# Order of the gpsimd queue in delta_prompt: decay-gate adds, system stores and output stores in each pipeline trip

A Trainium2 kernel in raw Bass, reviewed for correctness before it was run.

## The reference

~~~python
import jax, jax.numpy as jnp
from jax import lax
import numpy as np
D_MODEL = 1024
BATCH = 1
SEQ = 2048
DEPTH = 1
DEC_BATCH = 8
DEC_SEQ = 8
PAST_LEN = 1024
PAGE_SIZE = 128
DILATED_GROUPS = ((128, 1), (512, 4), (2048, 16))
N_GROUPS = 3
HEADS_PER_GROUP = 4
HEAD_DIM_A = 64
N_HEADS_A = N_GROUPS * HEADS_PER_GROUP
WIDTH_A = N_HEADS_A * HEAD_DIM_A
STEPS_BACK = 128
A_BLOCK = 128
N_HEADS_B = 6
HEAD_DIM_B = 128
WIDTH_B = N_HEADS_B * HEAD_DIM_B
CONV_WIDTH = 4
CONV_DIM = 3 * WIDTH_B
GDN_CHUNK = 64
COL_QA = 0
COL_KA = COL_QA + WIDTH_A
COL_VA = COL_KA + WIDTH_A
COL_ZA = COL_VA + WIDTH_A
COL_QKVB = COL_ZA + WIDTH_A
COL_ZB = COL_QKVB + CONV_DIM
COL_AB = COL_ZB + WIDTH_B
COL_BB = COL_AB + N_HEADS_B
COL_GA = COL_BB + N_HEADS_B
COL_GB = COL_GA + D_MODEL
IN_WIDTH = COL_GB + D_MODEL
DEEPNORM_ALPHA = (2 * DEPTH) ** 0.25
DEEPNORM_BETA = (8 * DEPTH) ** -0.25
LN_EPS = 1e-5
RMS_EPS = 1e-6
kernel_name = 'dilated_swa_gated_deltanet_hybrid_step'
def alibi_slopes():
    i = jnp.arange(1, N_HEADS_A + 1, dtype=jnp.float32)
    return jnp.exp2(-8.0 * i / N_HEADS_A).reshape(N_GROUPS, HEADS_PER_GROUP)
def layer_norm(x, g, b):
    xf = x.astype(jnp.float32)
    mu = xf.mean(-1, keepdims=True)
    var = jnp.mean(jnp.square(xf - mu), -1, keepdims=True)
    return ((xf - mu) * lax.rsqrt(var + LN_EPS) * g.astype(jnp.float32) + b.astype(jnp.float32)).astype(x.dtype)
def l2norm(x):
    return x * lax.rsqrt(jnp.sum(jnp.square(x), -1, keepdims=True) + RMS_EPS)
def softmax_with_lse(s):
    m = s.max(-1, keepdims=True)
    p = jnp.exp(s - m)
    den = p.sum(-1, keepdims=True)
    return p / den, (m + jnp.log(den))[..., 0]
def dilated_group_prompt(q, k, v, dilation, slopes):
    B, S, H, dh = q.shape
    L = S // dilation
    nblk = -(-L // A_BLOCK)
    Lp = nblk * A_BLOCK
    def to_sub(t):
        t = t.reshape(B, L, dilation, H, dh).transpose(0, 2, 1, 3, 4)
        t = jnp.pad(t, ((0, 0), (0, 0), (0, Lp - L), (0, 0), (0, 0)))
        return t.reshape(B, dilation, nblk, A_BLOCK, H, dh)
    def with_prev(t):
        prev = jnp.pad(t[:, :, :-1], ((0, 0), (0, 0), (1, 0), (0, 0), (0, 0), (0, 0)))
        return jnp.concatenate([prev, t], axis=3)
    qs = to_sub(q)
    kk = with_prev(to_sub(k))
    vv = with_prev(to_sub(v))
    s = jnp.einsum('brnqhd,brnkhd->brnhqk', qs, kk, preferred_element_type=jnp.float32) * (dh ** -0.5)
    qi = jnp.arange(A_BLOCK)[:, None]
    kj = jnp.arange(2 * A_BLOCK)[None, :]
    steps = A_BLOCK + qi - kj
    blk = jnp.arange(nblk)[:, None, None]
    valid = (steps >= 0) & (steps <= STEPS_BACK) & (blk * A_BLOCK + kj - A_BLOCK >= 0)
    s = s - slopes[:, None, None] * (steps * dilation).astype(jnp.float32)
    s = jnp.where(valid[:, None], s, -jnp.inf)
    p, lse = softmax_with_lse(s)
    o = jnp.einsum('brnhqk,brnkhd->brnqhd', p, vv.astype(jnp.float32))
    o = o.reshape(B, dilation, Lp, H, dh)[:, :, :L].transpose(0, 2, 1, 3, 4).reshape(B, S, H, dh)
    lse = lse.transpose(0, 1, 2, 4, 3).reshape(B, dilation, Lp, H)[:, :, :L]
    lse = lse.transpose(0, 2, 1, 3).reshape(B, S, H)
    return o.astype(q.dtype), lse
def dilated_group_sample(q, k, v, kv_buf, dilation, slopes):
    B, T, H, dh = q.shape
    Lb = kv_buf.shape[1]
    steps = jnp.arange(STEPS_BACK + 1)
    idx = Lb + jnp.arange(T)[:, None] - steps[None, :] * dilation
    valid = idx >= 0
    new_kv = jnp.stack([k, v], axis=2)
    from_buf = jnp.take(kv_buf, jnp.clip(idx, 0, Lb - 1), axis=1).astype(k.dtype)
    from_new = jnp.take(new_kv, jnp.clip(idx - Lb, 0, T - 1), axis=1)
    kvg = jnp.where((idx < Lb)[None, :, :, None, None, None], from_buf, from_new)
    s = jnp.einsum('bthd,btjhd->bhtj', q, kvg[:, :, :, 0], preferred_element_type=jnp.float32) * (dh ** -0.5)
    s = s - slopes[:, None, None] * (steps * dilation).astype(jnp.float32)
    s = jnp.where(valid, s, -jnp.inf)
    p, lse = softmax_with_lse(s)
    o = jnp.einsum('bhtj,btjhd->bthd', p, kvg[:, :, :, 1].astype(jnp.float32))
    return o.astype(q.dtype), lse.transpose(0, 2, 1), new_kv
def combine_groups(outs, lses):
    alpha = jax.nn.softmax(jnp.stack(lses, 0), axis=0)
    o = jnp.stack(outs, 0) * alpha[..., None].astype(outs[0].dtype)
    G, B, T, H, dh = o.shape
    return o.transpose(1, 2, 0, 3, 4).reshape(B, T, G * H * dh)
def short_conv(u, buf, w):
    T = u.shape[1]
    ext = jnp.concatenate([buf.astype(u.dtype), u], axis=1)
    out = ext[:, 0:T] * w[0]
    for i in range(1, CONV_WIDTH):
        out = out + ext[:, i:i + T] * w[i]
    return jax.nn.silu(out), ext[:, T:]
def gated_delta_rule(q, k, v, g, beta, S0):
    B, T, H, dk = q.shape
    dv = v.shape[-1]
    C = GDN_CHUNK
    n = -(-T // C)
    pad = n * C - T
    def chunks(t):
        t = jnp.pad(t, ((0, 0), (0, pad)) + ((0, 0),) * (t.ndim - 2))
        t = t.reshape((B, n, C) + t.shape[2:])
        return jnp.moveaxis(jnp.moveaxis(t, 3, 2), 1, 0)
    qc, kc, vc, gc, bc = chunks(q), chunks(k), chunks(v), chunks(g), chunks(beta)
    G = jnp.cumsum(gc, axis=-1)
    causal = jnp.tril(jnp.ones((C, C), dtype=bool))
    strict = jnp.tril(jnp.ones((C, C), dtype=bool), -1)
    dmask = jnp.exp(jnp.where(causal, G[..., :, None] - G[..., None, :], -jnp.inf))
    kb = kc * bc[..., None]
    lower = jnp.where(strict, jnp.einsum('...ik,...jk->...ij', kb, kc) * dmask, 0.0)
    rhs = jnp.concatenate([vc * bc[..., None], kb * jnp.exp(G)[..., None]], axis=-1)
    sol = lax.linalg.triangular_solve(jnp.eye(C, dtype=jnp.float32) + lower, rhs, left_side=True, lower=True)
    u, w = sol[..., :dv], sol[..., dv:]
    intra = jnp.einsum('...ik,...jk->...ij', qc, kc) * dmask
    def step(S, xs):
        q_i, k_i, u_i, w_i, G_i, a_i = xs
        v_new = u_i - jnp.einsum('bhck,bhkv->bhcv', w_i, S)
        o = jnp.einsum('bhck,bhkv->bhcv', q_i * jnp.exp(G_i)[..., None], S) + jnp.einsum('bhij,bhjv->bhiv', a_i, v_new)
        g_last = G_i[..., -1]
        S = S * jnp.exp(g_last)[..., None, None] + jnp.einsum(
            'bhck,bhcv->bhkv', k_i * jnp.exp(g_last[..., None] - G_i)[..., None], v_new)
        return S, o
    S, o = lax.scan(step, S0, (qc, kc, u, w, G, intra))
    o = jnp.moveaxis(jnp.moveaxis(o, 0, 1), 2, 3).reshape(B, n * C, H, dv)[:, :T]
    return o, S
def trunk_layer(x, c, w_ada, b_ada, w_in, conv_w, a_log, dt_bias, gdn_norm, w_out_a, w_out_b, w_o, ln_g, ln_b,
                conv_buf, gdn_state, win_bufs):
    B, T, _ = x.shape
    f32 = jnp.float32
    shift, scale, gate = jnp.split((jax.nn.silu(c) @ w_ada + b_ada)[:, None, :], 3, axis=-1)
    h = x * (1 + scale) + shift
    proj = h @ w_in
    head_shape = (B, T, N_GROUPS, HEADS_PER_GROUP, HEAD_DIM_A)
    qa = proj[..., COL_QA:COL_KA].reshape(head_shape)
    ka = proj[..., COL_KA:COL_VA].reshape(head_shape)
    va = proj[..., COL_VA:COL_ZA].reshape(head_shape)
    slopes = alibi_slopes()
    outs, lses, new_kv = [], [], []
    for gi, (window, dil) in enumerate(DILATED_GROUPS):
        if win_bufs is None:
            o, lse = dilated_group_prompt(qa[:, :, gi], ka[:, :, gi], va[:, :, gi], dil, slopes[gi])
            keep = min(window, T)
            new_kv.append(jnp.stack([ka[:, T - keep:, gi], va[:, T - keep:, gi]], axis=2))
        else:
            o, lse, kv = dilated_group_sample(qa[:, :, gi], ka[:, :, gi], va[:, :, gi], win_bufs[gi], dil, slopes[gi])
            new_kv.append(kv)
        outs.append(o)
        lses.append(lse)
    att_a = combine_groups(outs, lses)
    branch_a = (att_a * jax.nn.silu(proj[..., COL_ZA:COL_QKVB])) @ w_out_a
    qkv, new_conv = short_conv(proj[..., COL_QKVB:COL_ZB], conv_buf, conv_w)
    qkv = qkv.astype(f32).reshape(B, T, 3, N_HEADS_B, HEAD_DIM_B)
    qb = l2norm(qkv[:, :, 0]) * (HEAD_DIM_B ** -0.5)
    kb = l2norm(qkv[:, :, 1])
    vb = qkv[:, :, 2]
    g = -jnp.exp(a_log.astype(f32)) * jax.nn.softplus(proj[..., COL_AB:COL_BB].astype(f32) + dt_bias.astype(f32))
    beta = jax.nn.sigmoid(proj[..., COL_BB:COL_GA].astype(f32))
    o_b, S_new = gated_delta_rule(qb, kb, vb, g, beta, gdn_state.astype(f32))
    o_b = o_b * lax.rsqrt(jnp.mean(jnp.square(o_b), -1, keepdims=True) + RMS_EPS) * gdn_norm.astype(f32)
    o_b = o_b.reshape(B, T, WIDTH_B).astype(x.dtype)
    branch_b = (o_b * jax.nn.silu(proj[..., COL_ZB:COL_AB])) @ w_out_b
    merged = jax.nn.sigmoid(proj[..., COL_GA:COL_GB]) * branch_a + jax.nn.sigmoid(proj[..., COL_GB:]) * branch_b
    out = merged @ w_o
    x_new = layer_norm(DEEPNORM_ALPHA * x + gate * out, ln_g, ln_b)
    return x_new, new_kv, new_conv, S_new
def setup_inputs(seed: int = 0) -> dict:
    key = jax.random.key(seed)
    ks = jax.random.split(key, 21)
    f32 = jnp.float32
    nrm = lambda k, shape, s: jax.random.normal(k, shape, f32) * s
    win_len = [min(w, PAST_LEN) for (w, _) in DILATED_GROUPS]
    win_shape = lambda L: (DEPTH, DEC_BATCH, L, 2, HEADS_PER_GROUP, HEAD_DIM_A)
    dt = jnp.exp(jax.random.uniform(ks[14], (DEPTH, N_HEADS_B), f32, np.log(1e-3), np.log(1e-1)))
    return {
        'x_prompt': nrm(ks[0], (BATCH, SEQ, D_MODEL), 1.0),
        'x_sample': nrm(ks[1], (DEC_BATCH, DEC_SEQ, D_MODEL), 1.0),
        'c_prompt': nrm(ks[2], (BATCH, D_MODEL), 1.0),
        'c_sample': nrm(ks[3], (DEC_BATCH, D_MODEL), 1.0),
        'cache_win1': nrm(ks[4], win_shape(win_len[0]), 1.0),
        'cache_win2': nrm(ks[5], win_shape(win_len[1]), 1.0),
        'cache_win3': nrm(ks[6], win_shape(win_len[2]), 1.0),
        'state_gdn': nrm(ks[7], (DEPTH, DEC_BATCH, N_HEADS_B, HEAD_DIM_B, HEAD_DIM_B), 0.2),
        'state_conv': nrm(ks[8], (DEPTH, DEC_BATCH, CONV_WIDTH - 1, CONV_DIM), 1.0),
        'w_ada': nrm(ks[9], (DEPTH, D_MODEL, 3 * D_MODEL), 0.5 * D_MODEL ** -0.5),
        'b_ada': nrm(ks[10], (DEPTH, 3 * D_MODEL), 0.01),
        'w_in': nrm(ks[11], (DEPTH, D_MODEL, IN_WIDTH), D_MODEL ** -0.5),
        'conv_w': nrm(ks[12], (DEPTH, CONV_WIDTH, CONV_DIM), CONV_WIDTH ** -0.5),
        'a_log': jnp.log(jax.random.uniform(ks[13], (DEPTH, N_HEADS_B), f32, 1.0, 16.0)),
        'dt_bias': dt + jnp.log(-jnp.expm1(-dt)),
        'gdn_norm': 1.0 + nrm(ks[15], (DEPTH, HEAD_DIM_B), 0.02),
        'w_out_a': nrm(ks[16], (DEPTH, WIDTH_A, D_MODEL), WIDTH_A ** -0.5),
        'w_out_b': nrm(ks[17], (DEPTH, WIDTH_B, D_MODEL), WIDTH_B ** -0.5),
        'w_o': nrm(ks[18], (DEPTH, D_MODEL, D_MODEL), DEEPNORM_BETA * D_MODEL ** -0.5),
        'ln_g': 1.0 + nrm(ks[19], (DEPTH, D_MODEL), 0.02),
        'ln_b': nrm(ks[20], (DEPTH, D_MODEL), 0.02),
    }
def reference(x_prompt, x_sample, c_prompt, c_sample, cache_win1, cache_win2, cache_win3, state_gdn, state_conv,
              w_ada, b_ada, w_in, conv_w, a_log, dt_bias, gdn_norm, w_out_a, w_out_b, w_o, ln_g, ln_b):
    win_caches = (cache_win1, cache_win2, cache_win3)
    xp, xs = x_prompt, x_sample
    n_p = xp.shape[0]
    zero_conv = jnp.zeros((n_p, CONV_WIDTH - 1, CONV_DIM), x_prompt.dtype)
    zero_state = jnp.zeros((n_p, N_HEADS_B, HEAD_DIM_B, HEAD_DIM_B), jnp.float32)
    acc_p = [[] for _ in range(N_GROUPS + 2)]
    acc_s = [[] for _ in range(N_GROUPS + 2)]
    for l in range(DEPTH):
        lw = (w_ada[l], b_ada[l], w_in[l], conv_w[l], a_log[l], dt_bias[l], gdn_norm[l],
              w_out_a[l], w_out_b[l], w_o[l], ln_g[l], ln_b[l])
        xp, kv_p, cv_p, s_p = trunk_layer(xp, c_prompt, *lw, zero_conv, zero_state, None)
        xs, kv_s, cv_s, s_s = trunk_layer(xs, c_sample, *lw, state_conv[l], state_gdn[l],
                                          (cache_win1[l], cache_win2[l], cache_win3[l]))
        for i, a in enumerate(list(kv_p) + [s_p.astype(x_prompt.dtype), cv_p]):
            acc_p[i].append(a)
        for i, a in enumerate(list(kv_s) + [s_s.astype(state_gdn.dtype), cv_s]):
            acc_s[i].append(a)
    win1_prompt, win2_prompt, win3_prompt, gdn_prompt, conv_prompt = [jnp.stack(a) for a in acc_p]
    win1_sample, win2_sample, win3_sample, gdn_sample, conv_sample = [jnp.stack(a) for a in acc_s]
    return (xp, xs, win1_prompt, win2_prompt, win3_prompt, gdn_prompt, conv_prompt,
            win1_sample, win2_sample, win3_sample, gdn_sample, conv_sample)
_drawn_inputs = setup_inputs
def setup_inputs(seed=0):
    import zlib
    import numpy as np
    out = dict(_drawn_inputs(seed))
    spreads = {}
    factors = {'cache_win1': 8.0,
     'cache_win2': 8.0,
     'cache_win3': 8.0,
     'gdn_norm': 8.0,
     'w_out_a': 4.192,
     'ln_g': 2.839,
     'ln_b': 2.949}
    for name, (base, spread) in spreads.items():
        noise = np.random.default_rng([zlib.crc32(name.encode()), seed]).standard_normal(out[name].shape)
        drawn = base * np.exp(spread * noise) if base else spread * noise
        out[name] = __import__('jax').numpy.asarray(drawn.astype(out[name].dtype))
    for name, factor in factors.items():
        out[name] = (out[name] * factor).astype(out[name].dtype)
    return out
~~~

## The kernel before

This version passed the check below.

Parts that the change does not touch are left out, as marked.

~~~python
from contextlib import ExitStack
import numpy as np
import concourse.bass as bass
from concourse import mybir
F32 = mybir.dt.float32
F32R = mybir.dt.float32r
ALU = mybir.AluOpType
ACT = mybir.ActivationFunctionType
AX = mybir.AxisListType
P = 128
D = 1024
KT = D // P
SEQ = 2048
NSEQ, TS = 8, 8
SAMP = NSEQ * TS
NT = SEQ + SAMP
NC = 1 + NSEQ
GROUPS = ((128, 1), (512, 4), (2048, 16))
NG = len(GROUPS)
HPG, DH = 4, 64
GW = HPG * DH
WA = NG * GW
NHB, DB = 6, 128
WB = NHB * DB
CONV = 3 * WB
TAPS = 4
PAST = tuple(min(w, 1024) for w, _ in GROUPS)
SEEN = [[p for p in range(n) if any((n + e - p) % d == 0 for e in range(TS))] for n, (_, d) in zip(PAST, GROUPS)]
KEPT = tuple(len(p) for p in SEEN)
ALPHA = 2.0 ** 0.25
LN_EPS = 1e-5
RMS_EPS = 1e-6
NBLK = SEQ // P
SUB = 32
T_CONV, T_Q, T_K, T_ZA, T_ZB, T_G = CONV // P, WA // P, WA // P, WA // P, WB // P, 2 * D // P
NAB = 2 * NHB
VW = GW + NAB
VSLOTS = 4
SIDE = TAPS + NSEQ * (TAPS - 1)
EXT = TAPS - 1 + TS
U_PRE = TAPS - 1
BLOCKS = ((512, 128, 1), (1, 512, 4), (4, 1, 16))
# ... lines 43 to 51 left out
KH = KT // 2
PT = SEQ // 2
HT = PT // 2
SS = SAMP // 2
HS = NSEQ // 2
CUT = (HT + SS) // 2
WIDE = HT + SS
UNITS = (((0, HT),), ((0, CUT), (CUT, CUT)))
SPAN = (PT, PT + SAMP)
N_CONV, N_QK = T_CONV // 2, NHB
KINDS = (("conv", T_CONV), ("q", T_Q), ("k", T_K), ("z", T_ZA + T_ZB), ("g", T_G))
KIND = [name for name, n in KINDS for _ in range(n // 2)]
BASE = {name: KIND.index(name) for name, _ in KINDS}
NPAIR = len(KIND)
LIGHT = list(range(N_CONV, NPAIR))
ORDER = [p for two in zip(range(N_CONV), LIGHT) for p in two] + LIGHT[N_CONV:]
AHEAD = {"11": (0, 4), "12": (1, 6), "22": (2, 0), "s1": (3, 1), "s2": (4, 2), "s4": (6, 5), "s3": (5, 3), "21": (3, 5)}
FORMS = ("11", "12", "s1", "s2", "22", "s4", "s3")
S_PRE, S_SAMP = TAPS - 1, TAPS - 1 + PT
S_W = S_SAMP + NSEQ * EXT
def modulate_and_project(nc, t, sc, ab, g_last, head):
    with ExitStack() as ctx:
        sb = lambda name, shape, dt=F32, where=ctx: where.enter_context(nc.sbuf_tensor(name, shape, dt))
# ... lines 75 to 78 left out
        LOW = (6, 4, 5, 1, 0, 2, 3)
# ... lines 80 to 114 left out
        bank = [ctx.enter_context(nc.psum_tensor(f"ps_f{b}", [P, 512], F32)) for b in range(8)]
        SETS, D_BANK, N_BANK = (bank[0:3], bank[3:6]), bank[6], bank[7]
        V_BANKS = SETS[1]
# ... lines 118 to 121 left out
        READ = [(s, m) for s in range(2) for m in ("11", "12", "21", "22")] + [(0, "21v")]
        ALL = [(s, m) for s in range(2) for m in FORMS] + [(0, "21v"), (1, "21")]
# ... lines 124 to 138 left out
        NQ = 2 * NPAIR
# ... lines 140 to 155 left out
        VB = [(s, g, b) for s in range(2) for g in range(NG) for b in range(8 * s, 8 * s + 8 + s)]
# ... lines 157 to 169 left out
        READY = (None, None, T1, T2, N4, None, T3)
# ... lines 171 to 236 left out
        def _(pe):
# ... lines 238 to 273 left out
            def feature(q, u):
                U = units(q - 1) + u
# ... lines 276 to 336 left out
        def _(act):
# ... lines 338 to 366 left out
            def copy_out(q, u, which):
                U = units(q - 1) + u
# ... lines 369 to 515 left out
        def _(dve):
# ... lines 517 to 580 left out
            def add(q, u, h, j):
                s = of_pass(q)
                U = units(q - 1) + u
# ... lines 584 to 834 left out
NSTAT = 2 * HPG
PAIR = 2 * DH
NP_ = HPG // 2
NPT = NG * NP_
MASKED = -1.0e30
HEAD = 4 * P
def first_pair(nc, t, scope):
    sb = lambda name, shape, where=scope: where.enter_context(nc.sbuf_tensor(name, shape, F32))
# ... lines 843 to 871 left out
def head_places(nc, coef_shape):
    with ExitStack() as early:
        sb = lambda name, shape: early.enter_context(nc.sbuf_tensor(name, shape, F32))
# ... lines 875 to 878 left out
    head.update(qk_in=nc.alloc_semaphore(name="head_qk_in"), v_in=nc.alloc_semaphore(name="head_v_in"),
                bias_in=nc.alloc_semaphore(name="head_bias_in"), ident_in=nc.alloc_semaphore(name="head_ident_in"))
# ... lines 881 to 887 left out
def sample_inputs(nc, t, scope, pair, first):
    sb = lambda where, name, shape: where.enter_context(nc.sbuf_tensor(name, shape, F32))
    with ExitStack() as early:
        pair.update(UA=sb(early, "UA_first", [P, 2, NHB, 2, P]), G_in=sb(early, "G_first", [P, 2, NHB, P]),
                    ET=sb(early, "ET_first", [P, 2, NHB, P]), xkq=sb(early, "xkq_first", [P, 4, NHB, 2, P]),
# ... lines 893 to 903 left out
def attend_prompt(nc, t, first, late, pair, g_last):
    with ExitStack() as ctx:
        sb = lambda name, shape, dt=F32: ctx.enter_context(nc.sbuf_tensor(name, shape, dt))
        pb = lambda name, shape: ctx.enter_context(nc.psum_tensor(name, shape, F32))
# ... lines 908 to 1171 left out
CACHED = sum(KEPT)
KT_C = CACHED // P
HALF = NSEQ // 2
QR = HPG * TS
NEWC = NG * SAMP
BANKS = [P + NEWC, KEPT[1]] + [512] * (KEPT[2] // 512)
KEYS = sum(BANKS)
COEF = ("beta", "neg_beta_eG", "eG", "decay_k", "decay_S", "G", "g", "c", "decay_kc", "norm_k", "log_c_G")
LEAST_C = 1.0e-30
def attend_samples(nc, t, late, ab, coef, eps_o, pair):
    NB = NBLK + 1
    with ExitStack() as ctx:
        sb = lambda name, shape, dt=F32: ctx.enter_context(nc.sbuf_tensor(name, shape, dt))
        pb = lambda name, shape: ctx.enter_context(nc.psum_tensor(name, shape, F32))
# ... lines 1186 to 1218 left out
        W = NHB * NBLK
        AT_SS = 2 * NB * NHB
# ... lines 1221 to 1228 left out
        ROUNDS = [list(range(r, min(r + 4, KT_C))) for r in range(0, KT_C, 4)] + ["new"]
# ... lines 1230 to 1377 left out
        def _(dve):
# ... lines 1379 to 1462 left out
            def sums_of_g():
# ... lines 1464 to 1466 left out
                for rows_, bl in (prompt, sample):
                    G = sums(0, rows_, bl).rearrange("p (b h) -> p b h", h=NHB)
# ... lines 1469 to 1475 left out
            def products():
                dve.wait_ge(a_done, 8)
                dve.tensor_tensor(c["decay_kc"], c["decay_k"], c["c"], ALU.mult).then_inc(v, 1)
                dve.scalar_tensor_tensor(out=c["neg_beta_eG"], in0=c["eG"], scalar=-1.0, in1=c["beta"],
                                         op0=ALU.mult, op1=ALU.mult).then_inc(v, 1)
            def gates(c):
                dve.wait_ge(pair["causal_in"], 16)
                dve.wait_ge(pair["G_first_in"], 32)
# ... lines 1484 to 1506 left out
            turned(0)
            gates(0), gates(1)
            maxima(1), shares(1)
            mask(0), mask(1)
# ... lines 1511 to 1559 left out
NCO = len(COEF)
LEVELS = [2 ** n for n in range(1, 7)]
BIG = 1.0e30
# ... lines 1563 to 1598 left out
NSUB = 2 * 2 * NHB * (P // SUB)
PIVOTS = SUB - 1
SUB_STEPS = steps_before(PIVOTS)
def state_inputs(nc, t, scope):
    sb = lambda where, name, shape: where.enter_context(nc.sbuf_tensor(name, shape, F32))
    sb(scope, "first_pair_place", [P, 2, 4, NHB, P])
    late = dict(st=sb(scope, "state_e", [P, NHB, NSEQ, P]))
    sb(scope, "xv_first_place", [P, 2, NHB, P])
    for name, shape in (("ident", [P, P]), ("ones", [P, P]), ("limit", [P, P]), ("level0", [P, P]), ("level0_T", [P, P]), ("tri", [P, 2, P]),
                        ("levels", [P, len(LEVELS), P // 2]), ("of_seq", [P, NSEQ, SAMP]), ("in_seq", [P, NSEQ]), ("x", [P, T_CONV, SAMP])):
        late[name] = sb(scope, f"{name}_e", shape)
    late["loaded"] = t["sem"]("e_loaded")
    return late
def delta_prompt(nc, t, coef, late, pair):
    NP2 = NBLK // 2
    with ExitStack() as ctx:
        sb = lambda name, shape, dt=F32: ctx.enter_context(nc.sbuf_tensor(name, shape, dt))
        sem = t["sem"]
        many = lambda name, n, shape: [sb(f"{name}{j}", shape) for j in range(n)]
        HW = [P, NHB, P]
        ident, causal_T = sb("ident_d", [P, P]), pair["causal_T"]
        xkq = [pair["xkq"][:, j] for j in range(4)] + many("xkq", 4, [P, NHB, 2, P])
        xv = [pair["xv"][:, j] for j in range(2)] + many("xv", 2, HW)
        G_in, ET = ([pair[n][:, j] for j in range(2)] for n in ("G_in", "ET"))
        UA = [pair["UA"][:, j] for j in range(2)] + many("UA", 4, [P, NHB, 2, P])
        k_dec, bv = many("k_dec", 4, HW), many("bv", 4, HW)
        TT = many("TT", 2, [P, 2, NHB, P])
        T, Y32, Y64 = many("T", 2, [P, NHB, 64]), many("Y32_", 2, [P, NHB, SUB]), many("Y64_", 2, [P, NHB, 64])
        sub_u, sub_w = [pair["sub_u"], sb("sub_u1", [NSUB, SUB, SUB])], [pair["sub_w"], sb("sub_w1", [NSUB, SUB // 2, SUB])]
        sub_prod = sb("sub_prod", [NSUB, SUB // 2, SUB])
        S, S_dec, rv, vn, qs, o = sb("S", HW), sb("S_dec", HW), sb("rv", HW), sb("vn", HW), sb("qs", HW), many("o_d", 2, HW)
        A = [ctx.enter_context(nc.psum_tensor(f"ps_a{b}", [P, 512], F32)) for b in range(4)]
        C = [ctx.enter_context(nc.psum_tensor(f"ps_c{b}", [P, 4, P], F32)) for b in range(4)]
        loaded, zeroed = sem("d_const"), sem("d_zeroed")
        xkq_in, xv_in = pair["xkq_in"] + [sem(f"xkq_in{j}") for j in range(4, 8)], pair["xv_in"] + [sem(f"xv_in{j}") for j in range(2, 4)]
        u_out, sub_in = pair["u_out"], [[pair["sub_in"][s], sem(f"sub_in{s}1")] for s in range(2)]
        sub_out, tt_in = sem("sub_out"), [[sem(f"tt_in{s}{j}") for j in range(2)] for s in range(2)]
        o_out, o_last, s_out = [sem(f"o_out{j}") for j in range(2)], sem("o_last"), sem("s_out")
        late.update(o_out=o_out, o_last=o_last, s_out=s_out)
        G_loaded, sub_ready = pair["G_loaded"], [pair["sub_ready"], sem("sub_ready1")]
        G_used = pair["G_used"]
        gram, k_turn, v_turn = pair["gram"], sem("k_turn"), sem("v_turn")
        Z32, YT32, TY32, Z64, YT64 = sem("Z32"), sem("YT32"), sem("TY32"), sem("Z64"), sem("YT64")
        kS, qS, Tr, kv, Av = sem("kS"), sem("qS"), sem("Tr"), sem("kv"), sem("Av")
        masked, sub_step, Td = pair["masked"], pair["sub_step"], sem("T_diag")
        Y32_put, T10_put, Y64_put = sem("Y32_put"), sem("T10_put"), sem("Y64_put")
        rv_put, S_put, o_put, faded = sem("rv_put"), sem("S_put"), sem("o_put"), sem("S_faded")
        E_done, kd_put, bv_put, TT32, TT64 = pair["E_done"], sem("kd_put"), sem("bv_put"), sem("TT32"), sem("TT64")
        qs_put, vn_put = sem("qs_put"), sem("vn_put")
        block = ctx.enter_context(nc.Block(name="delta_prompt"))
        at = {n: k for k, n in enumerate(COEF)}
        cf = lambda name, c, h: coef[:, c, at[name], h:h + 1]
        H3 = [slice(0, 3), slice(3, 6)]
        three = lambda bank: bank[:, 0:3 * P].rearrange("p (h n) -> p h n", n=P)
        ITS = range(-2, NP2)
        has, later = lambda p: 0 <= p < NP2, lambda p: 0 < p < NP2
        bank_of = lambda c, u: u if c % 2 == 0 else (3 + u) % 4
        def load_solution(q, p, s):
            q.wait_ge(sub_out, 16 * (p + 1))
            q.wait_ge(zeroed, 1 if p == 0 else 2)
            if p >= 2:
                q.wait_ge(Tr, 4 * (p - 2) + 4)
            w = t["w_d"][p].rearrange("(s a n) (c r) -> s a c n r", s=2, a=P // SUB, r=SUB)
            for a in range(P // SUB):
                dst = TT[p % 2].rearrange("p c h r -> p (c h) r")
                q.dma_start(dst[SUB * a + s:SUB * (a + 1):2, :, SUB * a:SUB * (a + 1)], w[s, a]).then_inc(tt_in[s][p % 2], 16)
        def load_system(q, p, s):
            for half in range(2):
                q.wait_ge(u_out[half], 64 * (p + 1))
            if p >= 2:
                q.wait_ge(sub_step, SUB_STEPS * (p - 1))
            q.dma_start(sub_u[p % 2][NSUB // 2 * s:NSUB // 2 * (s + 1)], system_of(t, p)).then_inc(sub_in[s][p % 2], 16)
        def store_system(q, c, s):
            q.wait_ge(masked, 3 * c + 3)
            for dst, src in system_blocks(t, c, UA[c % 6], s):
                q.dma_start(dst, src).then_inc(u_out[s], 16)
        @block.sync
        def _(sp):
            sp.dma_start(ident[:, :], t["ident"]).then_inc(loaded, 16)
            rows = t["conv_d"].rearrange("a p m -> p a m")
            def load_kq(p):
                for c in (2 * p, 2 * p + 1):
                    if c >= 8:
                        sp.wait_ge(qS, 2 * (c - 8) + 2)
                    tok = slice(P * c, P * (c + 1))
                    sp.dma_start(xkq[c % 8][:, :, 0, :], rows[:, NHB:2 * NHB, tok]).then_inc(xkq_in[c % 8], 16)
                    sp.dma_start(xkq[c % 8][:, :, 1, :], rows[:, 0:NHB, tok]).then_inc(xkq_in[c % 8], 16)
            def load_v(p):
                for c in (2 * p, 2 * p + 1):
                    if c >= 4:
                        sp.wait_ge(v_turn, c - 3)
                    sp.dma_start(xv[c % 4][:, :, :], rows[:, 2 * NHB:3 * NHB, P * c:P * (c + 1)]).then_inc(xv_in[c % 4], 16)
            def load_gates(p):
                for c in (2 * p, 2 * p + 1):
                    if c >= 2:
                        sp.wait_ge(G_used, c - 1)
                    sp.dma_start(G_in[c % 2][:, :, :].rearrange("p h n -> p (h n)"), t["G_rows"][c].partition_broadcast(P)).then_inc(G_loaded[c % 2], 16)
            def start_solve(p):
                if p >= 2:
                    sp.wait_ge(sub_out, 16 * (p - 1))
                sp.dma_start(sub_w[p % 2][:, :, :], t["sub_ident"]).then_inc(sub_ready[p % 2], 16)
            def solution(p):
                sp.wait_ge(sub_step, SUB_STEPS * (p + 1))
                sp.dma_start(t["w_d"][p], sub_w[p % 2][:, :, :].rearrange("p c r -> p (c r)")).then_inc(sub_out, 16)
                load_solution(sp, p, 0)
            def system(p):
                store_system(sp, 2 * p, 0), store_system(sp, 2 * p + 1, 0)
                load_system(sp, p, 0)
            def samples():
                for name in ("ident", "ones", "limit", "level0", "level0_T"):
                    sp.dma_start(late[name][:, :], t[name]).then_inc(late["loaded"], 16)
                for name, src in (("tri", "tri_incl"), ("levels", "levels"), ("of_seq", "of_seq")):
                    sp.dma_start(late[name][:, :, :], t[src]).then_inc(late["loaded"], 16)
                sp.dma_start(late["in_seq"][:, :], t["in_seq"]).then_inc(late["loaded"], 16)
                sp.dma_start(late["x"][:, :, :], t["conv_d"][:, :, SEQ:].rearrange("a p n -> p a n")).then_inc(late["loaded"], 16)
                sp.wait_ge(qS, 2 * (NBLK - 4))
                for s in range(NSEQ):
                    sp.dma_start(late["st"][:, :, s, :], t["state_gdn"][s].rearrange("h k v -> k h v")).then_inc(late["loaded"], 16)
            for it in ITS:
                if it == -1:
                    start_solve(1)
                    solution(0)
                    system(1)
                if has(it + 3) and it + 3 > 1:
                    load_gates(it + 3)
                    load_kq(it + 3)
                if later(it + 2) and it >= 0:
                    start_solve(it + 2)
                if later(it + 2):
                    load_v(it + 2)
                if later(it + 1):
                    solution(it + 1)
                if later(it + 2) and it >= 0:
                    system(it + 2)
                if it == NP2 - 2:
                    samples()
            sp.wait_ge(S_put, 2 * NBLK)
            sp.dma_start(t["gdn_p"].rearrange("h k v -> k h v"), S[:, :, :]).then_inc(s_out, 16)
            sp.wait_ge(o_put, 2 * NBLK)
            sp.dma_start(t["o_d"][P * (NBLK - 1):P * NBLK, :], o[(NBLK - 1) % 2][:, :, :].rearrange("p h v -> p (h v)")).then_inc(o_last, 16)
        @block.gpsimd
        def _(pool):
            def store(c):
                pool.wait_ge(o_put, 2 * c + 2)
                pool.dma_start(t["o_d"][P * c:P * (c + 1), :], o[c % 2][:, :, :].rearrange("p h v -> p (h v)")
                               ).then_inc(o_out[c % 2], 16)
            def gates(c):
                pool.wait_ge(G_loaded[c % 2], 16 * (c // 2))
                if c >= 2:
                    pool.wait_ge(masked, 3 * (c - 2) + 3)
                pool.tensor_tensor(ET[c % 2][:, :, :], G_in[c % 2][:, :, :], heads2(causal_T), ALU.add).then_inc(G_used, 1)
            pool.memset(TT[0][:, :, :, :], 0.0).then_inc(zeroed, 1)
            pool.memset(TT[1][:, :, :, :], 0.0)
            for x in (T[0], T[1]):
                pool.memset(x[0:SUB, :, SUB:], 0.0)
            pool.memset(S[:, :, :], 0.0).then_inc(zeroed, 1)
            for it in ITS:
                if has(it + 1):
                    load_solution(pool, it + 1, 1)
                if later(it + 2):
                    store_system(pool, 2 * (it + 2), 1)
                if has(it):
                    store(2 * it)
                if later(it + 2):
                    store_system(pool, 2 * (it + 2) + 1, 1)
                    load_system(pool, it + 2, 1)
                if has(it + 3):
                    gates(2 * (it + 3)), gates(2 * (it + 3) + 1)
                if has(it) and has(it + 1):
                    store(2 * it + 1)
        @block.tensor
        def _(pe):
            pe.wait_ge(loaded, 16)
            pe.wait_ge(zeroed, 2)
            def grams(c, parts=range(3)):
                x = xkq[c % 8]
                if 0 in parts:
                    pe.wait_ge(xkq_in[c % 8], 32 * (c // 8 + 1))
                for u in parts:
                    if c % 2 and u:
                        pe.wait_ge(masked, 3 * (c - 1) + u)
                    elif c >= 2:
                        pe.wait_ge(kd_put if bank_of(c, u) < 2 else bv_put, c - c % 2 - 1)
                    for h in (2 * u, 2 * u + 1):
                        last = pe.matmul(A[bank_of(c, u)][:, 256 * (h % 2):256 * (h % 2 + 1)], x[:, h, 0, :],
                                         x[:, h, :, :].rearrange("p a n -> p (a n)"), start=True, stop=True)
                    last.then_inc(gram, 1)
            def turn_keys(c):
                pe.wait_ge(xkq_in[c % 8], 32 * (c // 8 + 1))
                if c % 2 == 0 and c:
                    pe.wait_ge(TT64, c - 1)
                elif c == 0:
                    pe.wait_ge(masked, 6)
                elif has(c // 2 + 1):
                    pe.wait_ge(masked, 3 * (c + 2) + 1)
                else:
                    pe.wait_ge(bv_put, c)
                bank = 2 * (c % 2)
                for h in range(NHB):
                    last = pe.transpose(A[bank + h // 3][:, P * (h % 3):P * (h % 3 + 1)], xkq[c % 8][:, h, 0, :], ident[:, :])
                last.then_inc(k_turn, 1)
            def turn_values(c):
                pe.wait_ge(xv_in[c % 4], 16 * (c // 4 + 1))
                if c % 2:
                    pe.wait_ge(kd_put, c + 1)
                elif c:
                    pe.wait_ge(TT64, c)
                for h in range(NHB):
                    last = pe.transpose(A[2 + h // 3][:, P * (h % 3):P * (h % 3 + 1)], xv[c % 4][:, h, :], ident[:, :])
                last.then_inc(v_turn, 1)
            lo, hi = slice(0, SUB), slice(SUB, 2 * SUB)
            lo2, hi2 = slice(2 * SUB, 3 * SUB), slice(3 * SUB, P)
            def couple32(c):
                b = 2 * (c % 2)
                u = UA[c % 6]
                pe.wait_ge(Td, c + 1)
                if c % 2:
                    pe.wait_ge(bv_put, c + 1)
                elif has(c // 2 + 1):
                    pe.wait_ge(masked, 3 * (c + 3) + 3)
                else:
                    pe.wait_ge(kd_put, c + 1)
                for h in range(NHB):
                    cols = slice(SUB * h, SUB * (h + 1))
                    pe.matmul(A[b][hi, cols], u[lo, h, 0, hi], T[c % 2][lo, h, lo], start=True, stop=True)
                    last = pe.matmul(A[b + 1][hi2, cols], u[lo2, h, 0, hi2], T[c % 2][lo2, h, lo], start=True, stop=True)
                last.then_inc(Z32, 1)
            def close32(c):
                b = 2 * (c % 2)
                x = TT[c // 2 % 2][:, c % 2]
                y = Y32[c % 2]
                pe.wait_ge(Y32_put, c + 1)
                for h in range(NHB):
                    cols = slice(SUB * h, SUB * (h + 1))
                    pe.matmul(A[b][lo, cols], y[hi, h, :], x[hi, h, hi], start=True, stop=True)
                    last = pe.matmul(A[b + 1][lo2, cols], y[hi2, h, :], x[hi2, h, hi2], start=True, stop=True)
                last.then_inc(YT32, 1)
                for h in range(NHB):
                    last = pe.matmul(A[b][hi, 192 + SUB * h:192 + SUB * (h + 1)], x[hi, h, hi], y[hi, h, :], start=True, stop=True)
                last.then_inc(TY32, 1)
            top, bot = slice(0, 64), slice(64, P)
            def couple64(c):
                b = 2 * (c % 2)
                pe.wait_ge(T10_put, c + 1)
                pe.wait_ge(TT32, c + 1)
                for h in range(NHB):
                    last = pe.matmul(A[b][bot, 64 * h:64 * (h + 1)], UA[c % 6][top, h, 0, bot], T[c % 2][top, h, :], start=True, stop=True)
                last.then_inc(Z64, 1)
            def close64(c):
                b = 2 * (c % 2)
                x = TT[c // 2 % 2][:, c % 2]
                pe.wait_ge(Y64_put, c + 1)
                for h in range(NHB):
                    last = pe.matmul(A[b + 1][top, 64 * h:64 * (h + 1)], Y64[c % 2][bot, h, :], x[bot, h, bot], start=True, stop=True)
                last.then_inc(YT64, 1)
            def keys_state(c):
                x = xkq[c % 8]
                for z in range(2):
                    if c:
                        pe.wait_ge(S_put, 2 * (c - 1) + z + 1)
                    for h in range(3 * z, 3 * z + 3):
                        last = pe.matmul(C[z][:, h % 3, :], x[:, h, 0, :], S[:, h, :], start=True, stop=True)
                    last.then_inc(kS, 1)
            def queries_state(c, parts=range(2)):
                x = xkq[c % 8]
                for z in parts:
                    if c:
                        pe.wait_ge(o_put, 2 * (c - 1) + z + 1)
                    for h in range(3 * z, 3 * z + 3):
                        last = pe.matmul(C[2 + z][:, h % 3, :], x[:, h, 1, :], S[:, h, :], start=True, stop=True)
                    last.then_inc(qS, 1)
            def solved(c):
                for z in range(2):
                    pe.wait_ge(rv_put, 2 * c + z + 1)
                    if z == 0:
                        pe.wait_ge(TT64, c + 1)
                    for h in range(3 * z, 3 * z + 3):
                        last = pe.matmul(C[z][:, h % 3, :], TT[c // 2 % 2][:, c % 2, h, :], rv[:, h, :], start=True, stop=True)
                    last.then_inc(Tr, 1)
            def outputs(c):
                for z in range(2):
                    pe.wait_ge(vn_put, 2 * c + z + 1)
                    for h in range(3 * z, 3 * z + 3):
                        last = pe.matmul(C[z][:, h % 3, :], k_dec[c % 4][:, h, :], vn[:, h, :], start=True, stop=True)
                    last.then_inc(kv, 1)
                for z in range(2):
                    pe.wait_ge(qs_put, 2 * c + z + 1)
                    for h in range(3 * z, 3 * z + 3):
                        last = pe.matmul(C[2 + z][:, h % 3, :], UA[c % 6][:, h, 1, :], vn[:, h, :], start=True, stop=True)
                    last.then_inc(Av, 1)
            for it in ITS:
                a, b, c = 2 * (it + 2), 2 * (it + 1), 2 * it
                if it == -1:
                    turn_keys(b)
                if has(it + 1):
                    turn_values(b)
                if has(it):
                    solved(c)
                    outputs(c)
                if later(it + 2):
                    grams(a), grams(a + 1, (0,))
                if has(it):
                    keys_state(c + 1)
                if later(it + 2):
                    grams(a + 1, (1, 2))
                if has(it):
                    queries_state(c + 1)
                if has(it + 1):
                    turn_keys(b + 1)
                if has(it):
                    solved(c + 1)
                if has(it + 1):
                    couple32(b)
                    turn_values(b + 1)
                if has(it):
                    outputs(c + 1)
                if has(it + 1):
                    close32(b)
                    keys_state(b)
                    couple64(b), couple32(b + 1)
                    close64(b), close32(b + 1)
                    if has(it + 2):
                        turn_keys(b + 2)
                    couple64(b + 1)
# ... lines 1923 to 1926 left out
        def _(dve):
# ... lines 1928 to 1978 left out
            for it in ITS:
                a, b, c = 2 * (it + 2), 2 * (it + 1), 2 * it
                if it == -1:
                    solve(0, 5), solve(0, 6), solve(0, 7)
                if later(it + 1):
                    solve(it + 1, 3), solve(it + 1, 4)
                if has(it):
                    state(c)
                if later(it + 1):
                    solve(it + 1, 5), solve(it + 1, 6), solve(it + 1, 7)
                if later(it + 2):
                    mask(a)
                if has(it):
                    result(c)
                if later(it + 2):
                    mask(a + 1)
                if has(it):
                    residual(c + 1)
                if has(it + 1):
                    turn_diag(b), turn_diag(b + 1)
                if has(it):
                    state(c + 1)
                    result(c + 1)
                if has(it + 1):
                    residual(b)
                if later(it + 2):
                    solve(it + 2, 0), solve(it + 2, 1), solve(it + 2, 2)
        @block.scalar
        def _(act):
# ... lines 2008 to 2081 left out
            for it in ITS:
                a, b, c = 2 * (it + 2), 2 * (it + 1), 2 * it
                if has(it):
                    fade(c), queries(c), new_values(c)
                if has(it + 1):
                    keys(b), values(b)
                if later(it + 2):
                    decays(a), decays(a + 1)
                if has(it):
                    fade(c + 1), queries(c + 1)
                if has(it + 1):
                    keys(b + 1)
                if has(it):
                    new_values(c + 1)
                if has(it + 1):
                    keep32(b)
                    values(b + 1)
# ... lines 2099 to 2105 left out
def delta_samples(nc, t, coef, late, sc, tail):
    with ExitStack() as ctx:
        sb = lambda name, shape, dt=F32: ctx.enter_context(nc.sbuf_tensor(name, shape, dt))
        pb = lambda name, shape: ctx.enter_context(nc.psum_tensor(name, shape, F32))
        sem = t["sem"]
        R = SAMP
# ... lines 2112 to 2117 left out
        EB, EQ = sb("EB_e", [R, NHB, R]), sb("EQ_e", [R, NHB, R])
        LT, AT, T, TT = sb("LT_e", [R, NHB, R]), sb("AT_e", [R, NHB, R]), sb("T_e", [R, NHB, R]), sb("TT_e", [R, NHB, R])
        LV = [2, 4]
        Y = [sb(f"Y{b}_e", [R, NHB, R]) for b in LV]
# ... lines 2122 to 2130 left out
        D_ = ["zero0", "zero1", "sq", "gs", "gU", "in_four", "rsum", "n1", "n2", "r", "rq", "q_eG", "decay", "rel", "k_tok", "bv", "EB", "EQ",
# ... lines 2132 to 2134 left out
        A_ = ["ln", "rough", "decay", "E", "k_T", "LT", "AT", "sd0", "sd1", "sd2", "sd3", "vn", "qs", "sd4", "sd5"]
        T_ = ["norms", "decay", "G_rows", "k", "v", "k_T", "gk", "gq", "LT", "AT", "LT0", "kS0", "TY0", "YT0", "kS1", "LT1", "kS2",
# ... lines 2137 to 2175 left out
        def _(pe):
# ... lines 2177 to 2219 left out
            def add_keys(h):
# ... lines 2221 to 2227 left out
                pe_.done(last, f"kv{h}")
            def gates(k):
                for n in range(2):
                    pe.matmul(bank[5][SUB * n:SUB * (n + 1), :], sc[:, k, :], w_gate[:, k, 512 * n:512 * (n + 1)],
# ... lines 2232 to 2248 left out
            pe.wait_ge(gate_in, 32)
            gates(0), gates(1)
            for h in range(2, NHB):
                add_keys(h)
                gates(2 * h - 2) if h < 5 else None
                gates(2 * h - 1) if h < 5 else None
            for n in range(2):
                last = pe.matmul(bank[5][SUB * n:SUB * (n + 1), :], ones[0:1, 0:SUB], b_gate[:, 512 * n:512 * (n + 1)],
# ... lines 2257 to 2402 left out
SUP = 256
NSUP = SEQ // SUP
KA = WA // P
FEW = T_ZA + T_ZB
RAW = 2
RING_M = 4
RING_G = 3
NF = D // P
LASTW = SUP + SAMP
def first_blocks(nc, t, coef_shape):
    with ExitStack() as early:
        sb = lambda name, shape: early.enter_context(nc.sbuf_tensor(name, shape, F32))
# ... lines 2415 to 2419 left out
        with ExitStack() as rows:
            first["rows"] = rows.enter_context(nc.sbuf_tensor("rows_f", [P, 2, 2 * KA, P], F32))
# ... lines 2422 to 2425 left out
def merge_and_finish(nc, t, eps_o, first):
    with ExitStack() as ctx:
        def sb_in(scope):
            return lambda name, shape, dt=F32: scope.enter_context(nc.sbuf_tensor(name, shape, dt))
# ... lines 2430 to 2437 left out
        w_raw = [first["w_o_first"][:, :], sb("w_o_raw", [P, D])[:, :]]
        gates = sb("gates", [P, RING_G, 2, LASTW])
        two = lambda name, shape: [sb(f"{name}{j}", shape) for j in range(2)]
        least2, share2, total2, wd2 = two("least", [P, HPG]), two("share", [P, NG, HPG]), two("total", [P, HPG]), two("wd", [P, NG, HPG])
# ... lines 2442 to 2458 left out
        ps_m = [ctx.enter_context(nc.psum_tensor(f"ps_fm{b}", [P, 512], F32)) for b in range(RING_M)]
        with ExitStack() as early:
            ps_t = [early.enter_context(nc.psum_tensor(f"ps_ft{b}", [P, 4, P], F32)) for b in range(3)]
        ps_o = [ctx.enter_context(nc.psum_tensor(f"ps_out{j}", [P, 2, 512], F32)) for j in range(2)]
# ... lines 2463 to 2482 left out
        NB = NBLK + 1
        LAST = NSUP - 1
# ... lines 2485 to 2491 left out
        STEPS, SLOTS = 4 * (NB - 2), NF * (NSUP - 1)
        EVERY = STEPS // (STEPS - SLOTS + 1)
# ... lines 2494 to 2499 left out
        def _(sp):
# ... lines 2501 to 2513 left out
            def gate(n, f):
                v = NF * n + f
                if v >= RING_G:
                    sp.wait_ge(prod_done, v + 1 - RING_G)
                sp.dma_start(gates[:, v % RING_G, :, 0:width(n)], t["g_d"][f::NF, :, sup_tok(n)].rearrange("a p n -> p a n")
                             ).then_inc(gate_in[v % RING_G], 16)
            def load_m(b):
# ... lines 2521 to 2629 left out
        def _(dve):
# ... lines 2631 to 2679 left out
            def mult(n, f):
                v, w = NF * n + f, width(n)
                g = gates[:, v % RING_G, :, 0:w]
                dve.wait_ge(mm_done, v + 1)
                dve.wait_ge(gate_in[v % RING_G], 16 * (v // RING_G + 1))
# ... lines 2685 to 2894 left out
def layouts(x_prompt, x_sample, c_prompt, c_sample, state_conv, w_ada, b_ada, w_in, conv_w, **_):
    A = np.ascontiguousarray
# ... lines 2897 to 2913 left out
def tables():
# ... lines 2915 to 2942 left out
    more = dict(ones=one, tri=tri, tri_incl=np.stack([tri, tri * seq], 1), same=np.stack([one, one * seq], 1),
                upper_big=np.where(j > i, f(BIG), f(0)), level0=-pair(1), level0_T=np.ascontiguousarray(-pair(1).T),
                limit=np.where((j > i) | ~seq, f(BIG), f(0)),
                of_seq=np.tile((np.arange(NSEQ)[:, None] == np.arange(SAMP) // TS).astype(f), (P, 1, 1)),
# ... lines 2947 to 2958 left out
def program(nc, t):
    with ExitStack() as ctx:
        sb = lambda name, shape, dt=F32: ctx.enter_context(nc.sbuf_tensor(name, shape, dt))
        taken = []
        def sem(name):
            taken.append(nc.alloc_semaphore(name=name))
# ... lines 2965 to 2972 left out
        g_last = nc.alloc_semaphore(name="g_last")
# ... lines 2974 to 2981 left out
        with ExitStack() as inner:
            coef = inner.enter_context(nc.sbuf_tensor("coef", [P, NBLK + 1, len(COEF), NHB], F32))
# ... lines 2984 to 2994 left out
_SCRATCH = dict(G_rows=(NBLK, NHB * P), norm_d=(2 * NHB, NT), u_d=(NBLK // 2, P // SUB, 2 * NHB, SUB, SUB), w_d=(NBLK // 2, NSUB, SUB // 2 * SUB),
                gate_d=(NC, D), conv_d=(T_CONV, P, NT), q_d=(T_Q, P, NT), z_d=(T_ZA + T_ZB, P, NT), g_d=(T_G, P, NT),
                att_d=(KA, P, SEQ), stats_d=(SEQ, NG, NSTAT), att_s=(P, NPT, SAMP), o_d=(NT, WB), merged_d=(KT, P, NT))
_OUTS = dict(y_rows=(NT, D), k_T=(T_K, P, NT), v_out=(NG, NT, GW),
             conv_tail=(T_CONV, P, U_PRE + NSEQ * EXT), gdn_p=(NHB, P, P), gdn_s=(NSEQ, NHB, P, P))
def kernel(**inputs):
# ... lines 3001 to 3010 left out
    for name, a in arrays.items():
        a = np.ascontiguousarray(a)
        sent[f"in_{name}"] = a
        t[name] = nc.dram_tensor(f"in_{name}", a.shape, F32, kind="ExternalInput").ap()
    for name, shape in _SCRATCH.items():
        t[name] = nc.dram_tensor(f"scratch_{name}", shape, F32).ap()
    for name, shape in _OUTS.items():
        t[name] = nc.dram_tensor(f"out_{name}", shape, F32, kind="ExternalOutput").ap()
# ... lines 3019 to 3034 left out
~~~

## The change

The change interleaves the two `gates` adds with the system stores on the gpsimd queue, so that `ET` for the next pair is ready earlier in each trip. `gates(2 * (it + 3))` needs the same `masked` count as the preceding `store_system(pool, 2 * (it + 2), 1)`, and likewise for the odd chunk. The even add now no longer waits behind `store(2 * it)` and `load_system`, and the odd add no longer behind `load_system`. The set of instructions and every wait value stay the same.

~~~diff
--- before.py
+++ after.py
@@ -1756,15 +1756,18 @@
                 if has(it + 1):
                     load_solution(pool, it + 1, 1)
                 if later(it + 2):
                     store_system(pool, 2 * (it + 2), 1)
+                if has(it + 3):
+                    gates(2 * (it + 3))
                 if has(it):
                     store(2 * it)
                 if later(it + 2):
                     store_system(pool, 2 * (it + 2) + 1, 1)
+                if has(it + 3):
+                    gates(2 * (it + 3) + 1)
+                if later(it + 2):
                     load_system(pool, it + 2, 1)
-                if has(it + 3):
-                    gates(2 * (it + 3)), gates(2 * (it + 3) + 1)
                 if has(it) and has(it + 1):
                     store(2 * it + 1)
         @block.tensor
         def _(pe):
~~~

## The check

The check is the build for the chip, then a run in the instruction-level simulator with its race detector on. The run must end, and the outputs must be finite and agree with the reference within bounds. The ways it can end:

A. it passes
B. a data race: two accesses to the same memory (SBUF, PSUM or DRAM) that nothing orders, a PSUM bank conflict among them
C. a semaphore race: a wait that different increments can meet, or an increment or clear that is not ordered with a wait and can change what the wait sees
D. deadlock or hang: instructions wait on each other for ever, whether the build finds the cycle, the simulator stops, or the run times out
E. NaN or inf turns up in an output or on the way
F. wrong values: finite, but they differ from the reference by more than the check allows
G. a read of memory that was never written or still holds another tile's data, or an access out of bounds
H. the build refuses the kernel: no space, an operand or instruction that the hardware rules do not allow, or a check of the builder such as low-precision accumulation
I. the chip stops the program with an error

## The review, before the run

Only the order of work on the gpsimd queue changes. The risk is a wait that now stands ahead of something another queue needs. By the Trainium skill's architecture page, each engine runs its own instruction stream and meets the others only through semaphores, so a blocked wait holds everything behind it on that queue.

**ET reuse.** `gates(c)` overwrites `ET[c % 2]` after `masked >= 3 * (c - 2) + 3`. For c = 2(it+3) this is 3a+3 with a = 2(it+2), exactly what `store_system(pool, a, 1)` has just waited for. The odd chunk matches in the same way. Safe.

**G_in reuse.** `load_gates` waits for `G_used >= c - 1`. `G_used` still rises in chunk order, so the overwrite stays ordered. Safe.

**o, TT, u_out.** `store(2 * it)` and `store(2 * it + 1)` keep their waits. `load_system(pool, it + 2, 1)` still follows both of the pool's system stores. No access loses an ordering edge, so no new data race is seen.

**Trips it >= 0.** SP issues `load_gates(it + 3)` first in its trip. It needs only `G_used` counts from gates that the pool ran one trip earlier. `gates(2 * (it + 3))` can then complete before the trip's second system store. No cycle.

**Trip it = -2.** `later(0)` and `has(-2)` are false, so the pool runs `gates(2), gates(3)` as before. Their `G_loaded` target is 16 per slot, supplied by code before this block. Safe.

**Trip it = -1** is the place that deserves the least trust, because SP's order is special there:

`if it == -1: start_solve(1); solution(0); system(1)`

Only after that block does SP reach `load_gates(it + 3)`, which is `load_gates(2)` for chunks 4 and 5.

The pool's new order in this trip is:
1. `load_solution(pool, 0, 1)`
2. `store_system(pool, 2, 1)`
3. `gates(4)`
4. `store_system(pool, 3, 1)`
5. `gates(5)`
6. `load_system(pool, 1, 1)`

`gates(4)` waits for `G_loaded[0] >= 16 * (4 // 2)` = 32. Chunk 2's load supplied 16. The other 16 come only from SP's `load_gates(2)`. They cannot come earlier, because slot 0 of `G_in` is held until `gates(2)` has run.

SP must first get through `system(1)`, whose last step is `load_system(sp, 1, 0)`. That call waits on both halves: `q.wait_ge(u_out[half], 64 * (p + 1))`, which is 128 for p = 1.

`u_out[1]` gains 64 per pair, or 32 per chunk, if `system_blocks` gives two DMAs per chunk and half. That function is not shown, but the waits of 64 per pair fit this count. After chunks 0, 1 and 2 the value is 96. The last 32 come from `store_system(pool, 3, 1)`, which now stands behind `gates(4)`.

The cycle closes:
- The pool sits in `gates(4)` until SP issues `load_gates(2)`.
- SP sits in `load_system(sp, 1, 0)` until the pool issues `store_system(pool, 3, 1)`.

Neither wait has another source. In the earlier order both pool stores came before `gates(4)`, so `u_out[1]` reached 128, SP went on to `load_gates(2)`, and the pool followed. The new order would need SP to issue `load_gates(2)` before `system(1)` at it = -1.

PE, DVE and ScalarE soon run out of inputs and stop too. No wrong value can reach an output first, because the run does not end. Shapes, dtypes, space and numerics are untouched, so the build has no new reason to refuse.

The remaining doubt is in the omitted lines. They could make `u_out[1]` or `G_loaded[0]` run higher than the visible waits imply, but the earlier version's waits would then have been too weak.

Chances: A 4%, B 1%, C 1%, D 92%, E 0.5%, F 0.5%, G 0.5%, H 0.3%, I 0.2%.

Forecast: D.

## The result

The version deadlocked.

~~~text
DeadlockException: Deadlock detected!
simulate(): machine quiescent with 17 timeline(s) still parked — deadlock:
  core 0 I-21292: parked on SemWait { wait: SyncWait { sync_type: semaphore, id: 114, ant_name: Some("u_out1"), wait_mode: sem_ge_imm, wait_value: Some(128), wait_reg: None }, receive_overhead_ns: 0 }
  core 0 I-21555: parked on SemWait { wait: SyncWait { sync_type: semaphore, id: 118, ant_name: Some("G_loaded0"), wait_mode: sem_ge_imm, wait_value: Some(32), wait_reg: None }, receive_overhead_ns: 8 }
  core 0 I-21906: parked on SemWait { wait: SyncWait { sync_type: semaphore, id: 189, ant_name: Some("xv_in2"), wait_mode: sem_ge_imm, wait_value: Some(16), wait_reg: None }, receive_overhead_ns: 12 }
  core 0 I-23679: parked on SemWait { wait: SyncWait { sync_type: semaphore, id: 191, ant_name: Some("sub_in01"), wait_mode: sem_ge_imm, wait_value: Some(16), wait_reg: None }, receive_overhead_ns: 11 }
  core 0 I-26046: parked on SemWait { wait: SyncWait { sync_type: semaphore, id: 212, ant_name: Some("Tr"), wait_mode: sem_ge_imm, wait_value: Some(1), wait_reg: None }, receive_overhead_ns: 8 }
  core 0 I-26048: parked on DeviceAcquire { device: Engine { engine: Activation, component: WAIT_STAGE }, role: OTHER, parts: DeviceParts { mask: 65535, mode: 0 } }
  core 0 I-26050: parked on DeviceAcquire { device: Engine { engine: Activation, component: WAIT_STAGE }, role: OTHER, parts: DeviceParts { mask: 65535, mode: 0 } }
  core 0 I-26051: parked on DeviceAcquire { device: Engine { engine: Activation, component: WAIT_STAGE }, role: OTHER, parts: DeviceParts { mask: 65535, mode: 0 } }
  core 0 I-26052: parked on DeviceAcquire { device: Engine { engine: Activation, component: WAIT_STAGE }, role: OTHER, parts: DeviceParts { mask: 65535, mode: 0 } }
  core 0 I-26053: parked on DeviceAcquire { device: Engine { engine: Activation, component: WAIT_STAGE }, role: OTHER, parts: DeviceParts { mask: 65535, mode: 0 } }
  core 0 I-26054: parked on DeviceAcquire { device: Engine { engine: Activation, component: WAIT_STAGE }, role: OTHER, parts: DeviceParts { mask: 65535, mode: 0 } }
  core 0 I-26055: parked on DeviceAcquire { device: Engine { engine: Activation, component: WAIT_STAGE }, role: OTHER, parts: DeviceParts { mask: 65535, mode: 0 } }
  core 0 I-26057: parked on DeviceAcquire { device: Engine { engine: Activation, component: WAIT_STAGE }, role: OTHER, parts: DeviceParts { mask: 65535, mode: 0 } }
  core 0 I-26061: parked on DeviceAcquire { device: Engine { engine: 
~~~

## The repair

A later version passed the same check. Against the failing version:

~~~diff
--- before.py
+++ after.py
@@ -1751,28 +1751,30 @@
             pool.memset(TT[1][:, :, :, :], 0.0)
             for x in (T[0], T[1]):
                 pool.memset(x[0:SUB, :, SUB:], 0.0)
             pool.memset(S[:, :, :], 0.0).then_inc(zeroed, 1)
             for it in ITS:
                 if has(it + 1):
                     load_solution(pool, it + 1, 1)
                 if later(it + 2):
                     store_system(pool, 2 * (it + 2), 1)
-                if has(it + 3):
+                if has(it) and has(it + 3):
                     gates(2 * (it + 3))
                 if has(it):
                     store(2 * it)
                 if later(it + 2):
                     store_system(pool, 2 * (it + 2) + 1, 1)
-                if has(it + 3):
+                if has(it) and has(it + 3):
                     gates(2 * (it + 3) + 1)
                 if later(it + 2):
                     load_system(pool, it + 2, 1)
+                if has(it + 3) and not has(it):
+                    gates(2 * (it + 3)), gates(2 * (it + 3) + 1)
                 if has(it) and has(it + 1):
                     store(2 * it + 1)
         @block.tensor
         def _(pe):
             pe.wait_ge(loaded, 16)
             pe.wait_ge(zeroed, 2)
             def grams(c, parts=range(3)):
                 x = xkq[c % 8]
                 if 0 in parts:
~~~

## Which parts matter

Each of these was run through the same check:

- only the part of the repair at lines 1760 to 1760 (from `if has(it + 3):`) of the failing version: deadlocked, as before
- only the part of the repair at lines 1766 to 1766 (from `if has(it + 3):`) of the failing version: deadlocked, as before
- only the part of the repair at lines 1770 to 1770 (from `if has(it) and has(it + 1):`) of the failing version: failed with a data race ("RaceCondition: Single-core race (core 0) / WRITE(ET_first) without proper synchronization with prior op WRITE(ET_first) which is Pool instruction #260, but this WRITE is only synchronized with Pool instructions through #254. / Prior Instruction I-21541 :  PL TensorTensor wait:S[UA_done]>=3 out=[dt.float32@ET_first_set:[[1536, 128], [1, 768]]] in=[dt.float32@G_first_set:[[1536, 128], [1, 768]], dt.float32@causal_T_set:[[128, 128], [0, 6], [1, 128]]] op=AluOpType.add  update:S[G_used]++1")
- the repair without its part at lines 1760 to 1760 (from `if has(it + 3):`) of the failing version: failed with a data race ("RaceCondition: Single-core race (core 0) / WRITE(ET_first) without proper synchronization with prior op WRITE(ET_first) which is Pool instruction #260, but this WRITE is only synchronized with Pool instructions through #254. / Prior Instruction I-21541 :  PL TensorTensor wait:S[UA_done]>=3 out=[dt.float32@ET_first_set:[[1536, 128], [1, 768]]] in=[dt.float32@G_first_set:[[1536, 128], [1, 768]], dt.float32@causal_T_set:[[128, 128], [0, 6], [1, 128]]] op=AluOpType.add  update:S[G_used]++1")
- the repair without its part at lines 1766 to 1766 (from `if has(it + 3):`) of the failing version: failed with a data race ("RaceCondition: Single-core race (core 0) / WRITE(ET_first) without proper synchronization with prior op WRITE(ET_first) which is Pool instruction #260, but this WRITE is only synchronized with Pool instructions through #254. / Prior Instruction I-21541 :  PL TensorTensor wait:S[UA_done]>=6 out=[dt.float32@ET_first_set+768:[[1536, 128], [1, 768]]] in=[dt.float32@G_first_set+768:[[1536, 128], [1, 768]], dt.float32@causal_T_set:[[128, 128], [0, 6], [1, 128]]] op=AluOpType.add  update:S[G_used]++1")
- the repair without its part at lines 1770 to 1770 (from `if has(it) and has(it + 1):`) of the failing version: deadlocked, as before

## Why

The fault is the place of `gates(2 * (it + 3))` on the gpsimd queue in the trip `it == -1`. There a = 2(it+2) = 2, and the add is for chunk 2(it+3) = 4.

**Code order, gpsimd, `it == -1`.**
1. `load_solution(pool, 0, 1)`
2. `store_system(pool, 2, 1)`
3. `gates(4)`
4. `store_system(pool, 3, 1)`
5. `gates(5)`
6. `load_system(pool, 1, 1)`

**Code order, sync, `it == -1`.**
1. `start_solve(1)`
2. `solution(0)`
3. `system(1)`, which ends in `load_system(sp, 1, 0)`
4. `load_gates(2)`
5. `load_kq(2)`
6. `load_v(1)`

`load_system(sp, 1, 0)` waits for both halves of `u_out` to reach 64 * 2 = 128. The pool's share of half 1 includes `store_system(pool, 3, 1)`, which stands behind `gates(4)`. `gates(4)` waits for `G_loaded[0]` at 16 * (4 // 2) = 32. The DMA that brings it there is chunk 4's, in `load_gates(2)`, behind `load_system(sp, 1, 0)` on sync. Sync waits for the pool and the pool for sync.

The message shows both ends: `u_out1` at 128 and `G_loaded0` at 32. The other named semaphores fit work further down.
- `sub_in01` at 16 is supplied by the very DMA behind sync's wait.
- `xv_in2` at 16 is `turn_values(2)` on PE, fed by `load_v(1)`.
- `Tr` at 1 comes from `solved(0)`, which follows `turn_values(2)` in PE's trip `it == 0`.

In trips with `it >= 0`, sync issues `load_gates(it + 3)` before `system(it + 2)`, so the early add is harmless there. The repair keeps it there and passes.

**The repair.** Lines 1760 and 1766 take the early adds out of the trips with `it < 0`. Line 1770 puts both adds back in those trips, after `load_system`. At `it == -1` the pool then issues its store of chunk 3 before `gates(4)`, `u_out1` can reach 128, and sync goes on to `load_gates(2)`. This cures the cycle: no wait is dropped or lowered.

**What the runs of parts decide.**
- Without 1770, `gates(2)` to `gates(5)` are never issued, and the run deadlocked.
- With 1770 alone, chunks 2 and 3 are added twice at `it == -2`. The reported race on `ET_first` names a prior write with `UA_done>=3`. That is 3 * (2 - 2) + 3, the wait of `gates(2)`.
- Without 1760, `gates(2)` is doubled and the same write is reported.
- Without 1766, `gates(3)` is doubled. The prior write has `UA_done>=6` and offset 768.
- 1760 alone drops `gates(2)` and `gates(4)`. 1766 alone drops `gates(3)` and `gates(5)` and leaves `gates(4)` ahead of the store. Both deadlocked.

So all three lines are needed as a set, since two remove the adds and one restores them. By the shown waits, the cure itself is the move of `gates(4)` past `store_system(pool, 3, 1)`.

`gates(5)` already stood after that store. By the shown waits it could stay ahead of `load_system(pool, 1, 1)`: chunk 5's load needs `G_used` at 4, which `gates(3)` completes if chunks 0 and 1 were counted earlier. The need for 1766 is then to avoid a second `gates(3)` and, as line 1770 puts the even add after `load_system`, to keep the odd add behind the even one, so that `G_used` still rises in chunk order. A variant that delays only the even add is not run.

**Not settled.** The messages of the three deadlocked partial runs are not printed, so "as before" does not prove the same pair of waits. `system_blocks` is left out, so the value at which `u_out1` stood is inferred. The message is cut off before all 17 timelines are named.

## On a chip

The chip would hang too: two in-order queues hold semaphore waits that only each other's later instructions can satisfy. This rests on the code and on the Trainium skill's page on debugging hangs, which names an unsatisfiable set of semaphore waits as a cause of kernel hangs; no run on a chip is shown.

## The review in hindsight

The review was right in letter and in cause, and it named both semaphores and both values that the tool printed for the two ends of the cycle. The deciding step was to list the two queues side by side for the one trip where sync's order differs: "Trip it = -1 is the place that deserves the least trust, because SP's order is special there". It then counted `gates(4)` to 32 and `load_system(sp, 1, 0)` to 128, and found each supplier behind the other's wait. It also separated the trips with `it >= 0`, where the repair keeps the early adds and passes.

The count of 32 per chunk on `u_out[1]` rests on lines left out, and the review said so. Its remark that sync would have to issue `load_gates(2)` before `system(1)` is another possible cure, and it is not run. No real flaw decided anything here.

## What to carry to other kernels

When a wait moves earlier on one queue, list what now stands behind it, and find on which queue and after which waits its supplier is issued. Do this for prologue and epilogue trips separately, because a queue with a special order there can close a cycle that the steady trips do not have. When instructions move under new conditions, check that over all the trips each of them is still issued exactly once: of the partial runs here, those with missing adds deadlocked and those with doubled adds raced.
